# A change to a kernel

A Trainium2 kernel in raw Bass. Each change is traced through the code before it is run; then its result is given, and at the end why.

## The inputs

From the reference program:

~~~python
D_MODEL = 1024
BATCH = 1
SEQ = 512
DEPTH = 2
HEAD_DIM = 64
NSA_HEADS = 8
NSA_KV_GROUPS = 1
NSA_HPG = NSA_HEADS // NSA_KV_GROUPS
SB_HEADS = 4
SB_HEAD_DIM = 128
ROPE_THETA = 500000.0
ROT_DIM = HEAD_DIM // 4
CMP_BLOCK = 32
CMP_STRIDE = 16
CMP_HIDDEN = 256
SEL_BLOCK = 64
SEL_TOP_N = 8
WINDOW = 512
Q_BLOCK = 128
D_FF = 4 * D_MODEL
RMS_EPS = 1e-6
NSA_W = NSA_HEADS * HEAD_DIM
KV_W = NSA_KV_GROUPS * HEAD_DIM
SB_W = SB_HEADS * SB_HEAD_DIM
IN_W = NSA_W + 6 * KV_W + 3 * NSA_HEADS + 3 * SB_W + 2 * D_MODEL
GRID_W = 64
CTX_LEN = 256
N_MIXERS = 2
D_FF_2 = 4 * D_MODEL
N_MOD = 6
NORM_EPS = 1e-6
MLA_HEADS = 8
MLA_NOPE = 128
MLA_ROPE = 64
MLA_V = 128
MLA_Q_RANK = 384
MLA_KV_RANK = 256
ROPE_BASE = 10000.0
GLA_HEADS = 4
GLA_DK = D_MODEL // 2 // GLA_HEADS
GLA_DV = D_MODEL // GLA_HEADS
GLA_GATE_RANK = 16
GLA_TAU = 16.0
GLA_CHUNK = 64
_drawn_inputs = setup_inputs
def setup_inputs(seed=0):
    out = dict(first_inputs(seed))
    for name, value in second_inputs(seed + 1).items():
        if name != "x":
            out[name + "_2"] = value
    return out
def setup_inputs(seed=0):
    import zlib
    import numpy as np
    out = dict(_drawn_inputs(seed))
    spreads = {}
    factors = {'ctx_2': 2.671,
     'norm_g_2': 5.792,
     'mla_g_q_2': 8.0,
     'mla_g_kv_2': 8.0,
     'gla_b_gate_2': 6.349,
     'gla_g_o_2': 8.0}
    for name, (base, spread) in spreads.items():
        noise = np.random.default_rng([zlib.crc32(name.encode()), seed]).standard_normal(out[name].shape)
        drawn = base * np.exp(spread * noise) if base else spread * noise
        out[name] = jnp.asarray(drawn.astype(out[name].dtype))
    for name, factor in factors.items():
        out[name] = (out[name] * factor).astype(out[name].dtype)
    return out
~~~

## The kernel

This version passes the check below. Parts that the changes do not touch are left out, as marked.

~~~python
from contextlib import ExitStack, contextmanager
import numpy as np
import concourse.bass as bass
from concourse import mybir
F32 = mybir.dt.float32
F32R = mybir.dt.float32r
I32 = mybir.dt.int32
U32 = mybir.dt.uint32
ALU = mybir.AluOpType
ACT = mybir.ActivationFunctionType
AX_X = mybir.AxisListType.X
P = 128
D = 1024
KT = D // P
SEQ = 512
CTX = 256
TOK = SEQ + CTX
# ... lines 18 to 22 left out
HEADS = 8
SBH = 4
CMP_T, CMP_S = 32, 16
NC = (SEQ - CMP_T) // CMP_S + 1
NCP = 32
QT = SEQ // P
# ... lines 29 to 41 left out
GH = 4
# ... lines 43 to 65 left out
    same = (r[:, None] // CH) == (r[None, :] // CH)
# ... lines 67 to 77 left out
    tok = np.arange(SEQ)
    row, col = (tok // 64).astype(f), (tok % 64).astype(f)
# ... lines 80 to 90 left out
def load_unit(sp, k, n, src, width=UNIT, it=0, per=0):
# ... lines 92 to 111 left out
        last = pe.matmul(out, wlo, xhi, start=False, stop=stop)
# ... lines 113 to 118 left out
def dense_tile(pe, k, outs, w_tiles, x_hi, x_lo, tok, x_wait=None, rows=None):
# ... lines 120 to 124 left out
        last = mm3(pe, outs, whi, wlo, xs, i == 0, i == len(w_tiles) - 1)
# ... lines 126 to 132 left out
def keep_busy(pe, k, count, bank=4):
    for _ in range(count):
# ... lines 135 to 137 left out
    def __init__(self, k, name, src, kt, tok, bank, it=0, sems=None, adds=None):
        self.k, self.src, self.kt, self.tok, self.bank, self.it = k, src, kt, tok, bank, it
# ... lines 140 to 143 left out
        self.squared, self.summed, self.root, self.column, self.inverse, self.diag, self.spread, self.gathered = self.sems
        self.sums = self.rb = k.ps[:, bank * 512:bank * 512 + tok]
        self.stat, self.nst = k.ps[:, 3584:3584 + self.nt], k.nst
    def at(self, it):
        return Norm(self.k, self.name, self.src, self.kt, self.tok, self.bank, it, self.sems)
    def act_square(self, act, t):
        k, tok = self.k, self.tok
# ... lines 151 to 160 left out
    def act_all(self, act, before=None):
# ... lines 162 to 176 left out
        k, tok = self.k, self.tok
# ... lines 178 to 182 left out
        k, tok = self.k, self.tok
# ... lines 184 to 202 left out
    def act_context_first(self, act, before=None):
# ... lines 204 to 225 left out
    def pe_all(self, pe, before=5):
# ... lines 227 to 256 left out
            dve.tensor_scalar(k.diag[:, j * P:(j + 1) * P], k.c["ident"], self.nst[:, j:j + 1], None,
                              ALU.mult).then_inc(self.diag, 1)
class Normed:
    def __init__(self, k, name, norm, hi, lo, parts):
        self.k, self.norm, self.hi, self.lo, self.parts = k, norm, hi, lo, parts
        self.scaled, self.hi_done, self.lo_done = [k.sem(f"{name}_{s}") for s in ("scaled", "hi_done", "lo_done")]
    def dve(self, dve):
# ... lines 264 to 266 left out
        def lo(t):
            dve.wait_ge(self.hi_done, np_ * (t + 1))
            for c0, w, scale, shift in self.parts:
                src = k.sqt[:, t % 2, c0:c0 + w]
                hi = self.hi[:, t, c0:c0 + w].bitcast(F32)
                dst = self.lo[:, t, c0:c0 + w]
# ... lines 273 to 297 left out
class Residual:
    def __init__(self, k, name, norm, x, parts):
        self.k, self.norm, self.x, self.parts = k, norm, x, parts
        self.scaled, self.even, self.odd = [k.sem(f"{name}_{s}") for s in ("scaled", "even", "odd")]
# ... lines 302 to 316 left out
    def wait(self, e, t):
        e.wait_ge(self.odd if t % 2 else self.even, t // 2 + 1)
# ... lines 319 to 338 left out
    ring, tiles = 4, 2 * UNITS_QKV - 4 + 2 * QT
# ... lines 340 to 343 left out
        def _(sp):
            for n in range(n0 + 2, n0 + UNITS_QKV):
                load_unit(sp, k, n, stream(n))
            for sem in norm.sems:
                sp.sem_clear(sem)
# ... lines 349 to 375 left out
        def _(dve):
            dve.tensor_copy(b.g, b.g_next).then_inc(g_taken, 1)
            dve.wait_ge(g_taken, 1)
            normed.dve(dve)
            for u in range(2, UNITS_QKV):
                split_lo(dve, k, n0 + u)
# ... lines 382 to 417 left out
def stage_rope(nc, k, b):
    turned, half1, half2, rotated = k.sem("rope_turned"), k.sem("rope_cos"), k.sem("rope_sin"), k.sem("rope_done")
    gated, flipped = k.sem("gate_sigmoid"), k.sem("value_flipped")
# ... lines 421 to 423 left out
    with nc.Block() as block:
        @block.sync
        def _(sp):
            for u in range(2):
                sp.dma_start(b.cw[:, u, :], b.cw_src[u]).then_inc(b.cw_loaded[u], 16)
            for c in range(2):
                for r in range(2 if c == 0 else 1):
                    sp.dma_start(b.w2[:, c, :, 64 * r:64 * r + 64],
                                 b.w2_src[c].rearrange("(h p) n -> p h n", p=P)).then_inc(b.small_loaded, 16)
                sp.dma_start(b.pe[:, c, :], b.pe_src[c]).then_inc(b.small_loaded, 16)
            for u in range(2, 4):
                sp.dma_start(b.cw[:, u, :], b.cw_src[u]).then_inc(b.cw_loaded[u], 16)
        @block.tensor
        def _(pe):
            for i, src in enumerate(srcs):
                pe.matmul(k.ps[:, i * 512:(i + 1) * 512], k.c["rope_perm"], src, start=True, stop=True).then_inc(turned, 1)
            for t in range(QT):
                pe.transpose(k.ps[:, 3072 + t * P:3072 + (t + 1) * P], b.vv[:, t * P:(t + 1) * P], k.c["ident"]).then_inc(flipped, 1)
            pe.wait_ge(gated, 1)
            for t in range(QT):
                pe.transpose(k.ps[:, 3584 + t * 24:3584 + (t + 1) * 24], b.gate_t[0:24, t * P:(t + 1) * P],
                             k.c["ident"][0:24, 0:24]).then_inc(flipped, 1)
        @block.gpsimd
        def _(pool):
            for i, src in enumerate(srcs):
                if i >= 2:
                    pool.wait_ge(rotated, i - 1)
                pool.tensor_tensor(k.sqt[:, i % 2, 0:SEQ], src, b.cos, ALU.mult).then_inc(half1, 1)
        @block.vector
        def _(dve):
            for i, dst in enumerate(dsts):
                dve.wait_ge(turned, i + 1)
                if i:
                    dve.wait_ge(rotated, i)
                dve.tensor_tensor(k.acc[:, 0:SEQ], k.ps[:, i * 512:(i + 1) * 512], b.sin, ALU.mult).then_inc(half2, 1)
                dve.wait_ge(half2, i + 1)
                dve.wait_ge(half1, i + 1)
                dve.tensor_tensor(dst, k.acc[:, 0:SEQ], k.sqt[:, i % 2, 0:SEQ], ALU.add).then_inc(rotated, 1)
        @block.scalar
        def _(act):
            act.activation(b.gate_t[0:24, :], b.gate_t[0:24, :], ACT.Sigmoid).then_inc(gated, 1)
            act.wait_ge(flipped, QT)
            act.activation(b.v[:, :, :].rearrange("p a b -> p (a b)"), k.ps[:, 3072:3584], ACT.Copy)
            act.wait_ge(flipped, 2 * QT)
            act.activation(b.gate[:, :, :].rearrange("p a b -> p (a b)"), k.ps[:, 3584:3584 + 96], ACT.Copy)
def stage_compress(nc, k, b):
    added, hidden, gelu, turned, copied, outs_ready = (
        k.sem(f"cmp_{s}") for s in ("pe_added", "hidden", "gelu", "turned", "copied", "out"))
    half = CMP_T // 4
    with nc.Block() as block:
        @block.vector
        def _(dve):
            dve.wait_ge(b.small_loaded, 80)
            for c in range(2):
                view = b.kv_cmp[:, c, :].rearrange("p (c r) -> p r c", r=CMP_S)
                for h in range(2):
                    dve.tensor_tensor(b.blk[:, c, h * half:(h + 1) * half, 0:NC],
                                      view[:, 0:CMP_S:2, h:h + NC],
                                      b.pe[:, c, h * half:(h + 1) * half].unsqueeze(2).to_broadcast([P, half, NC]),
                                      ALU.add).then_inc(added, 1)
        @block.tensor
        def _(pe):
# ... lines 486 to 494 left out
            def turn(c):
# ... lines 496 to 499 left out
                last.then_inc(turned, 1)
# ... lines 501 to 504 left out
            pe.wait_ge(copied, 1)
# ... lines 506 to 508 left out
            pe.wait_ge(copied, 2)
# ... lines 510 to 513 left out
        def _(act):
            for c in range(2):
                act.wait_ge(hidden, c + 1)
                act.activation(b.hid_row[:, c, :], k.ps[0:NC, c * 512:c * 512 + 256], ACT.Gelu_apprx_tanh).then_inc(gelu, 1)
            for c in range(2):
                act.wait_ge(turned, c + 1)
                src = k.ps[:, 1024 + 512 * c:1024 + 512 * c + 2 * NCP].rearrange("p (h c) -> p h c", c=NCP)
                act.activation(b.hid[:, c, :, 0:NC], src[:, :, 0:NC], ACT.Copy).then_inc(copied, 1)
            act.wait_ge(outs_ready, 1)
            act.activation(b.kc[:, 0:NC], k.ps[:, 2048:2048 + NC], ACT.Copy)
            act.wait_ge(outs_ready, 2)
            act.activation(b.vc[0:NC, :], k.ps[0:NC, 2560:2560 + 64], ACT.Copy)
def stage_cmp_attention(nc, k, b):
# ... lines 527 to 532 stand in the diff
        return own, other
    with nc.Block() as block:
        @block.tensor
        def _(pe):
            for t in range(QT):
                for h in range(HEADS):
                    r = slice(64 * (h % 2), 64 * (h % 2) + 64)
                    a = t * 512 + 2048 * (h % 2) + h // 2 * NCP
                    last = pe.matmul(k.ps[:, a:a + NC], b.q[r, h // 2, t * P:(t + 1) * P], b.kc[r, 0:NC],
                                     start=True, stop=True)
                last.then_inc(scored, 1)
            for t in range(QT):
                pe.wait_ge(probs, t // 2 + 1)
                for h in range(HEADS):
                    a = t * 512 + 2048 * (h // 4) + h % 4 * P
                    last = pe.transpose(k.ps[0:NC, a:a + P], b.pc[:, t, h, 0:NC], k.c["ident"])
                last.then_inc(flipped, 1)
        @block.vector
        def _(dve):
            n = 0
            def link(ins):
                nonlocal n
# ... lines 555 to 557 left out
            for br in range(2):
                dve.wait_ge(k_hi, br + 1)
                dve.scalar_tensor_tensor(b.ks_lo[:, br, :], b.kr[:, br, :], K_SCALE, b.ks_hi[:, br, :].bitcast(F32),
                                         ALU.mult, ALU.subtract)
            by_tile = lambda c: k.c[c].rearrange("p (t c) -> p t c", c=NCP)
            def bias_max(half):
                ts = slice(2 * half, 2 * half + 2)
                dve.wait_ge(scored, 2 * half + 2)
# ... lines 566 to 574 left out
                dve.tensor_tensor(s, s, top.unsqueeze(3).to_broadcast([P, 2, HEADS, NC]), ALU.subtract).then_inc(masked, 1)
            def stat(half, i):
                return b.cst[:, i, 2 * HEADS * half:2 * HEADS * (half + 1)].rearrange("p (t h) -> p t h", h=HEADS)
            def normalise(half):
                ts = slice(2 * half, 2 * half + 2)
                dve.wait_ge(expd, half + 1)
                s = b.pc[:, ts, :, 0:NC]
# ... lines 582 to 585 left out
                seen = by_tile("cmpvis")[:, ts, 0].unsqueeze(2).to_broadcast([P, 2, HEADS])
                link(dve.tensor_tensor(stat(half, 3), stat(half, 3), seen, ALU.mult))
                dve.tensor_tensor(s, s, stat(half, 3).unsqueeze(3).to_broadcast([P, 2, HEADS, NC]), ALU.mult).then_inc(probs, 1)
            bias_max(0)
# ... lines 590 to 609 stand in the diff
                act.wait_ge(masked, half + 1)
                s = b.pc[:, 2 * half:2 * half + 2, :, 0:NC]
                act.activation(s, s, ACT.Exp, scale=HD ** -0.5).then_inc(expd, 1)
                split_queries(2 * half)
                split_queries(2 * half + 1)
            for h in range(4, HEADS):
                split_queries(h)
                if h % 2:
                    copy((h - 5) // 2)
            copy(2)
            copy(3)
# ... lines 621 to 628 stand in the diff
                if h:
                    pool.wait_ge(q_lo, h)
# ... lines 631 to 637 stand in the diff
    SCORES, FLIPS, VALUES = 0, 3 * 512, 6 * 512
    P_RING, ST_RING, AHEAD = 6, 8, 3
    def at_step(i):
# ... lines 641 to 648 left out
    with nc.Block() as block:
        @block.tensor
        def _(pe):
            def scores(i):
                u, h, br, t = at_step(i)
                w = (t + 1) * P
                if i >= 3:
                    pe.wait_ge(s["expd"], i - 2)
# ... lines 657 to 659 left out
                pe.matmul(score_tile(i, 0, w), q, b.ks_lo[:, br, 0:w], start=False, stop=True,
                          skip_group_check=True).then_inc(s["scored"], 1)
            def flips(i):
                u, h, br, t = at_step(i)
                pe.wait_ge(s["scaled"], i + 1)
                if i >= 3:
                    pe.wait_ge(s["pt_lo"], i - 2)
                out = flip_tile(i, (t + 1) * P)
                for j in range(t + 1):
                    last = pe.transpose(out[:, j * P:(j + 1) * P], b.p[:, i % P_RING, j * P:(j + 1) * P], k.c["ident"])
                last.then_inc(s["flipped"], 1)
            def values(u, part):
                h, br, j = u // 2, u % 2, QT - 1 - part
                bank = VALUES + (h % 2) * 512
# ... lines 674 to 691 stand in the diff
                if i + AHEAD < STEPS:
                    scores(i + AHEAD)
# ... lines 694 to 701 stand in the diff
                u, h, br, t = at_step(i)
                dve.wait_ge(s["scored"], i + 1)
                dve.tensor_reduce(stat(i, 0), score_tile(i, 0, (t + 1) * P), AX_X, ALU.max,
                                  negate=True).then_inc(s["maxed"], 1)
            def invert(i):
                dve.wait_ge(s["expd"], i + 1)
                dve.reciprocal(stat(i, 2), stat(i, 1)).then_inc(s["inverted"], 1)
            def low(i):
                u, h, br, t = at_step(i)
                w = (t + 1) * P
                hi, lo = (x[:, 0:t + 1, t * P:w] for x in b.pt[u % 2])
                dve.wait_ge(s["pt_hi"], i + 1)
                dve.tensor_tensor(lo, flip_tile(i, w).rearrange("p (j q) -> p j q", q=P), hi.bitcast(F32),
                                  ALU.subtract).then_inc(s["pt_lo"], 1)
            def head_low(h):
                bank, rows = VALUES + (h % 2) * 512, slice(64 * (h % 2), 64 * (h % 2) + 64)
                dve.wait_ge(s["hi_done"], h + 1)
                dve.tensor_tensor(b.onlo[rows, h // 2, :], k.ps[0:64, bank:bank + 512], b.onhi[rows, h // 2, :].bitcast(F32),
                                  ALU.subtract).then_inc(s["lo_done"], 1)
# ... lines 721 to 724 left out
            for i in range(STEPS):
                if i + 2 < STEPS:
                    invert(i + 2)
# ... lines 728 to 735 stand in the diff
            for i in range(STEPS):
                u, h, br, t = at_step(i)
                p = b.p[:, i % P_RING, 0:(t + 1) * P]
                pool.wait_ge(s["inverted"], i + 1)
                pool.tensor_scalar(p, p, stat(i, 2), b.gate[:, t, 3 * h + 1 + br:3 * h + 2 + br], ALU.mult,
                                   ALU.mult).then_inc(s["scaled"], 1)
        @block.scalar
        def _(act):
            def exps(i):
                u, h, br, t = at_step(i)
                w = (t + 1) * P
                act.wait_ge(s["maxed"], i + 1)
                if i >= P_RING:
                    act.wait_ge(s["flipped"], i - P_RING + 1)
                act.activation(b.p[:, i % P_RING, 0:w], score_tile(i, 0, w), ACT.Exp, bias=stat(i, 0),
                               accum_out=stat(i, 1)).then_inc(s["expd"], 1)
            def high(i):
                u, h, br, t = at_step(i)
                w = (t + 1) * P
                act.wait_ge(s["flipped"], i + 1)
                if u >= 2:
                    act.wait_ge(s["summed"], u - 1)
                act.activation(b.pt[u % 2][0][:, 0:t + 1, t * P:w], flip_tile(i, w).rearrange("p (j q) -> p j q", q=P),
# ... lines 759 to 766 stand in the diff
                high(i)
# ... lines 768 to 774 stand in the diff
             "lo_done")
    s = {n: k.sem(f"sb_{n}") for n in names}
    order = list(range(QT))[::-1]
    TOTALS = QT - 1
    with nc.Block() as block:
        @block.sync
        def _(sp):
            for n in range(n0, n0 + 2):
                load_unit(sp, k, n, stream(n))
        @block.gpsimd
        def _(pool):
            pool.memset(b.tot, 0.0).then_inc(s["zeroed"], 1)
            pool.wait_ge(s["zeroed"], 1)
            with pool.Fori(0, SBH) as it:
                for i, j in enumerate(order[:-1]):
                    pool.wait_ge(s["soft"], QT * it + i + 1)
                    if i:
                        pool.wait_ge(s["totals"], TOTALS * it + i)
                    pool.tensor_tensor(b.tot[:, j, j * P:SEQ], b.sp[:, j, j * P:SEQ], b.tot[:, j + 1, j * P:SEQ],
                                       ALU.add).then_inc(s["totals"], 1)
# ... lines 795 to 800 left out
        def masked_scores(pe, H, j):
            pe.matmul(k.ps[:, j * 512:j * 512 + P], k.c["ident"], k.c["sbneg"], start=True, stop=False, skip_group_check=True)
            pe.matmul(k.ps[:, j * 512:j * 512 + SEQ - j * P], b.kst[:, j * P:(j + 1) * P],
                      b.sbq[:, H, j * P:SEQ], start=False, stop=True, skip_group_check=True).then_inc(s["scored"], 1)
        def head(pe, it, last_head):
# ... lines 806 to 823 left out
            last.then_inc(s["summed"], 1)
# ... lines 825 to 831 left out
        def _(pe):
            pe.wait_ge(s["staged"], 1)
            for j in order:
                masked_scores(pe, 0, j)
            keep_busy(pe, k, 12, 5)
            for it in range(SBH):
                head(pe, it, it == SBH - 1)
        @block.vector
        def _(dve):
            for it in range(SBH):
# ... lines 842 to 847 left out
                if it == 0:
# ... lines 849 to 851 left out
                    dve.tensor_tensor(b.early_lo, k.raw[:, n0 % 2, :], b.early_hi.bitcast(F32),
                                      ALU.subtract).then_inc(k.w_lo, 1)
                dve.wait_ge(s["summed"], it + 1)
                dve.tensor_copy(b.oshi[:, it, :], k.ps[:, 2048:2560]).then_inc(s["hi_done"], 1)
                dve.wait_ge(s["hi_done"], it + 1)
# ... lines 857 to 882 left out
        def _(act):
            stage_keys(act, 0)
            with act.Fori(0, SBH - 1) as it:
                head_a(act, it, False)
            head_a(act, SBH - 1, True)
def stage_merge(nc, k, b, stream, n0):
# ... lines 889 to 891 left out
    per = UNITS_MERGE // TURNS
    with nc.Block() as block:
        @block.sync
        def _(sp):
            for n in range(n0 + 2, n0 + UNITS_MERGE + 2):
                load_unit(sp, k, n, stream(n))
# ... lines 898 to 927 left out
        def _(act):
            split_hi(act, k, n0 + 1)
            def turn(it, last_turn):
                for pr in range(PAIRS):
                    base = PAIRS * it + pr
                    for u in range(3):
                        if u < 2:
                            for m in range(2):
# ... lines 936 to 941 left out
                                bank = 5 + m if early else i
# ... lines 943 to 988 left out
def stage_project(nc, k, name, stream, n0, xhi, xlo, y, tok, last_unit, y_norm, split=0, pause=8):
# ... lines 990 to 993 left out
        def _(sp):
            for n in range(n0 + 2, min(n0 + 4 + 2, last_unit)):
                load_unit(sp, k, n, stream(n))
# ... lines 997 to 1009 left out
        def _(dve):
            for u in range(split, 2):
                split_lo(dve, k, n0 + u)
            for j in range(KT):
                y_norm.dve_gather(dve, j)
                if j % 2 and j // 2 + 2 < 5:
                    split_lo(dve, k, n0 + j // 2 + 2)
# ... lines 1017 to 1030 left out
def stage_mlp(nc, k, name, stream, n0, y, hid_hi, hid_lo, tok, post, pre, last_unit, y_norm, post_norm=None,
# ... lines 1032 to 1039 left out
    res = Residual(k, f"{name}_r", n_post, k.x, post)
# ... lines 1041 to 1046 left out
    with nc.Block() as block:
# ... lines 1048 to 1065 left out
        def _(pool):
            res.pool(pool)
            if ada:
                with pool.Fori(0, FF_GROUPS) as it:
                    for j in range(1, KT):
                        pool.wait_ge(m["scaled"], KT * it + j + 1)
                        if j >= 2:
                            pool.wait_ge(m["context"], (KT - 1) * it + j - 1)
                        pool.tensor_tensor(ada.context, ada.context, ada.scaled[:, j % 2, :], ALU.add).then_inc(m["context"], 1)
# ... lines 1075 to 1136 left out
        def _(act):
# ... lines 1138 to 1143 left out
            def scale_rows(it, j):
# ... lines 1145 to 1147 left out
                dst = ada.scaled[:, j % 2, :] if j else ada.context
# ... lines 1149 to 1173 left out
            def take_rows(it):
                act.wait_ge(m["summed"], it + 1)
                act.activation(k.mod[:, bass.ds((FF_GROUPS * ada.layer + it) * 2 * ADA_C, 2 * ADA_C)],
                               k.ps[:, 3584:3584 + 2 * ADA_C], ACT.Copy).then_inc(m["out"], 1)
# ... lines 1178 to 1187 left out
        def _(dve):
# ... lines 1189 to 1193 left out
            def latent_rows(it, j):
# ... lines 1195 to 1199 left out
                else:
                    dve.wait_ge(m["summed"], it)
                    dve.tensor_scalar(ada.latent, ada.raw[0], k.cv[:, 0, 0:1], None, ALU.mult).then_inc(m["latent"], 1)
            def group(it, first, last_group):
                for j in range(T1):
# ... lines 1205 to 1209 left out
                    dve.tensor_tensor(hid_lo[:, j, 0:tok], sq, hid_hi[:, j, 0:tok].bitcast(F32),
                                      ALU.subtract).then_inc(s["hid_lo"], 1)
# ... lines 1212 to 1215 left out
                for j in range(T2):
# ... lines 1217 to 1227 left out
                    if last_group and j:
                        y_norm.dve_gather(dve, j - 1)
                if last_group:
                    y_norm.dve_gather(dve, T2 - 1)
            group(0, True, False)
            with dve.Fori(1, FF_GROUPS - 1) as it:
# ... lines 1234 to 1246 stand in the diff
            if next_unit is not None:
                next_norm.pe_context_first(pe)
            elif next_norm is not None:
                next_norm.pe_all(pe)
        @block.scalar
        def _(act):
            if reset is not None:
                act.wait_ge(reset, 1)
            norm.act_root(act)
            if next_unit is not None:
                next_norm.act_context_first(act, res.wait)
            elif next_norm is not None:
                next_norm.act_all(act, res.wait)
        @block.vector
        def _(dve):
            if reset is not None:
                dve.wait_ge(reset, 1)
            norm.dve_all(dve)
            res.dve(dve)
            if next_unit is not None:
                res.wait(dve, KT - 2)
                res.wait(dve, KT - 1)
# ... lines 1269 to 1274 left out
        def _(pool):
            res.pool(pool)
def stage_rope_tables(nc, k, b, positions, inv_freq, inputs, norm, stream):
# ... lines 1278 to 1283 left out
    with nc.Block() as block:
        @block.sync
        def _(sp):
            sp.dma_start(b.pos_i, positions.partition_broadcast(P)).then_inc(loaded, 16)
            sp.dma_start(b.inv, inv_freq).then_inc(loaded, 16)
            for dst, src in inputs[:2]:
                sp.dma_start(dst, src).then_inc(x_loaded, 16)
            for dst, src in inputs[2:]:
                sp.dma_start(dst, src).then_inc(inputs_loaded, 16)
            for n in range(2):
                load_unit(sp, k, n, stream(n))
            sp.wait_ge(inputs_loaded, 16 * len(inputs[2:]))
        @block.tensor
        def _(pe):
            pe.wait_ge(inputs_loaded, 16 * len(inputs[2:]))
            norm.pe_sum(pe)
            norm.pe_spread(pe)
# ... lines 1301 to 1356 left out
def parts_of(b, layer, norm, tok, shift=None):
    out = []
    for v, (c0, w) in enumerate(((0, SEQ), (SEQ, CTX))):
        if c0 < tok:
            part = (c0, w, b.sc[:, 4 * layer + norm, :, v])
            out.append(part if shift is None else part + (b.mod[:, 6 * layer + shift, :, v],))
    return out
def stage_norm_dense(nc, k, name, stream, n0, n_units, width, cols, out, tok, parts, norm, split=0, after=2, before=None, beyond=0):
    normed = Normed(k, f"{name}_h", norm, k.hhi, k.hlo, parts)
    ready, taken = k.sem(f"{name}_ready"), k.sem(f"{name}_taken")
    ring, per = 4, cols // P
    with nc.Block() as block:
        @block.sync
        def _(sp):
            for n in range(n0 + 2, n0 + n_units + after):
                load_unit(sp, k, n, stream(n))
            for sem in norm.sems:
                sp.sem_clear(sem)
# ... lines 1375 to 1387 left out
        def _(dve):
            if before is not None:
                before(dve)
            if split < min(n_units, 2):
                split_first(dve, k, n0 + split, min(n_units, 2) - split, width)
            normed.dve(dve)
            for u in range(2, n_units + beyond):
                split_lo(dve, k, n0 + u, width)
        @block.scalar
        def _(act):
            normed.act(act)
            for j in range(n_units * per):
                act.wait_ge(ready, j + 1)
                base, _ = tile_out(k, j % ring, tok)
                act.activation(out[:, j, 0:tok], k.ps[:, base:base + tok], ACT.Copy).then_inc(taken, 1)
                if j % per == per - 1 and j // per + 2 < n_units + beyond:
                    split_hi(act, k, n0 + j // per + 2, (ready, j + 1), width)
# ... lines 1405 to 1411 left out
def stage_values(nc, k, b, down, stream, n0):
    halves, added, rounded = k.sem("kr_halves"), k.sem("kr_added"), k.sem("kr_hi")
    ready, hi_done, taken = k.sem("values_ready"), k.sem("values_hi"), k.sem("values_taken")
    raw_hi, raw_lo = k.sem("values_raw_hi"), k.sem("values_raw_lo")
    ring, outs = 4, [(t, g) for t in range(TOK // P) for g in range(2)]
    ckv, src = down[:, 3:5, :], down[:, 5, :]
    by_sin, by_cos = b.kr_sin, b.kr_cos
    low, high = slice(0, 64), slice(64, P)
# ... lines 1420 to 1425 left out
        def _(sp):
            sp.wait_ge(k.w_lo, n0)
            sp.dma_start(b.mraw, stream(n0 + 1)[:, 0:MLA_U]).then_inc(k.w_loaded[(n0 + 1) % 2], 16)
# ... lines 1429 to 1464 left out
        def _(pool):
            pool.tensor_tensor(by_sin, src[high, :], b.axial[high, :], ALU.mult).then_inc(halves, 1)
            pool.tensor_tensor(by_cos, src[low, :], b.axial[low, :], ALU.mult).then_inc(halves, 1)
            pool.wait_ge(halves, 2)
            pool.tensor_tensor(by_cos, by_cos, by_sin, ALU.add).then_inc(added, 1)
# ... lines 1470 to 1533 left out
def stage_latent_attention(nc, k, b, stream, n0):
# ... lines 1535 to 1537 left out
    U = TOK // P
# ... lines 1539 to 1541 left out
    FLIPS, VALUES = 2048, 3072
# ... lines 1543 to 1580 left out
    def turned(i):
        _, w = keys(i % U)
        cols = slice((i % 2) * P, (i % 2) * P + P)
        hi, lo = b.pt[(i // 2) % 2]
        return (k.ps[:, FLIPS:FLIPS + w].rearrange("p (j q) -> p j q", q=P), hi[:, 0:w // P, cols], lo[:, 0:w // P, cols])
    with nc.Block() as block:
        @block.sync
        def _(sp):
            for h in range(1, MH):
                sp.wait_ge(k.w_lo, n0 + h)
                sp.dma_start(b.mraw, stream(n0 + h)[:, 0:MLA_U]).then_inc(k.w_loaded[(n0 + h) % 2], 16)
            sp.wait_ge(s["scored"], STEPS)
            for n in range(n0 + MH, n0 + MH + 2):
                load_unit(sp, k, n, stream(n))
# ... lines 1595 to 1597 left out
        def _(pe):
# ... lines 1599 to 1631 left out
            def values(h, pair):
                k0, w = keys(2 * pair)
                hi, lo = b.pt[(U // 2 * h + pair) % 2]
# ... lines 1635 to 1639 left out
                for j in range(n):
                    t = k0 // P + j
                    vhi, vlo = k.hhi[:, h, t * P:(t + 1) * P], k.hlo[:, h, t * P:(t + 1) * P]
# ... lines 1643 to 1662 left out
        def _(dve):
# ... lines 1664 to 1694 left out
            def low(i):
                src, hi, lo = turned(i)
                dve.wait_ge(s["pt_hi"], i + 1)
                dve.tensor_tensor(lo, src, hi.bitcast(F32), ALU.subtract).then_inc(s["pt_lo"], 1)
# ... lines 1699 to 1730 left out
        def _(pool):
            for i in range(STEPS):
                p = probs(i)
                pool.wait_ge(s["inverted"], i + 1)
                pool.tensor_scalar(p, p, stat(i, 2), k.c["ones"][:, 0:1], ALU.mult, ALU.mult).then_inc(s["scaled"], 1)
        @block.scalar
        def _(act):
# ... lines 1738 to 1760 left out
            def high(i):
                src, hi, lo = turned(i)
# ... lines 1763 to 1793 left out
def stage_gla(nc, k, b, a, stream, n0, normed):
# ... lines 1795 to 1821 left out
    with nc.Block() as block:
# ... lines 1823 to 1952 left out
        def _(pe):
            unit_ready(pe, k, QK0)
            keep_busy(pe, k, 8, 4)
            low, queries, keys = (unit_tiles(k, n0, 0, KT, P, 0), unit_tiles(k, QK0, 0, KT, P, 0),
# ... lines 1957 to 2066 left out
        def _(dve):
            normed.dve(dve)
            split_lo(dve, k, V)
            gate_bias(dve, 0)
            dve.wait_ge(s["reset"], 2)
            with dve.Fori(0, LAST) as it:
                turn_v(dve, it, False)
            turn_v(dve, LAST, True)
# ... lines 2075 to 2085 left out
        def turn_a(act, it, last_turn):
# ... lines 2087 to 2127 left out
            for t in range(2):
                act.activation(b.of[:, t, :], k.ps[:, PS_O[t]:PS_O[t] + 512], ACT.Copy).then_inc(s["o_out"], 1)
# ... lines 2130 to 2134 left out
            for t in range(2):
                act.wait_ge(s["value"], 2 * it + t + 1)
                act.activation(b.o_hi[:, t, :], b.of[:, t, :], ACT.Copy).then_inc(s["hi_done"], 1)
            if not last_turn:
                take_k(act, it + 1)
                split_hi(act, k, V + 4, (s["projected"], P0 + 9), it=it, per=4)
                act.wait_ge(s["lo_done"], 2 * it + 2)
# ... lines 2142 to 2144 left out
        def _(act):
            normed.act(act)
            act.wait_ge(s["low_out"], 1)
            for c0, w, at in LOW_AT:
                act.activation(b.lr[:, c0:c0 + w], k.ps[:, at:at + w], ACT.Copy).then_inc(s["low"], 1)
# ... lines 2150 to 2156 left out
def second_block(nc, k, a, b):
    at = k.at
# ... lines 2159 to 2189 left out
    with k.sem_scope():
        n = stage_mlp(nc, k, "mlp0", stream, n, y, hid_hi, hid_lo, TOK, parts_of(b, 0, 1, TOK), parts_of(b, 0, 2, TOK, 3), UNITS_2,
                      mlp_norm, mla_norm)
        stage_residual(nc, k, "mlp0r", y, TOK, parts_of(b, 0, 3, TOK), mlp_norm, gate_norm, units=((n, 1024), (n + 1, UNIT)))
    c = Bag()
    c.g_o = b.g_o
    low = at("gate_low", [P, 1, TOK], F32, 114)
    c.lr = low[:, 0, :]
    c.q, c.k, c.v = at("gla_q", [P, SEQ], F32, 117), at("gla_k", [P, TOK], F32, 119), at("gla_v", [P, 6, 256], F32, 122)
    c.sr, c.ke, c.of = at("silu_r", [P, 2, SEQ], F32, 128), at("k_end", [P, 2, TOK], F32, 132), at("gla_o", [P, 2, SEQ], F32, 132)
# ... lines 2200 to 2202 left out
    c.reset, c.y = at("chunk_reset", [P, TOK], F32, 156), at("y3", [P, KT, SEQ], F32, 159)
    c.w2s, c.bias, c.decay = at("gate2", [64, P], F32, 59.25), at("gate_bias", [P, 2], F32, 59.8125), at("decay", [P, 2, 12], F32, 59.875)
    c.o_norm = Norm(k, "o_norm", k.ps[:, 2048:3072].rearrange("p (t q) -> p t q", q=SEQ), 2, SEQ, 1)
    n = stage_gla(nc, k, c, a, stream, n, Normed(k, "gate1_h", gate_norm, k.hhi, k.hlo, parts_of(b, 1, 0, TOK, 0)))
# ... lines 2207 to 2213 stand in the diff
    a["axial"] = axial_table()
    a["cvec"] = np.stack([col(g["c_2"][0]), col(g["c_ctx_2"])], 2)
    a["ada_b"] = np.ascontiguousarray(g["ada_b_2"].reshape(ADA_TURNS, KT, P).transpose(2, 0, 1))
# ... lines 2217 to 2222 left out
    out.append(units(np.concatenate([g["mla_w_dq_2"][0], dkv, dkv[:, 256 + partner]], 1), KT, 256, U_DOWN))
    uq, ukv = g["mla_w_uq_2"][0], g["mla_w_ukv_2"][0]
    out.append(units(np.concatenate([ukv[:, 256 * h + P:256 * (h + 1)] for h in range(MH)], 1), 2, 1024, 1))
    for h in range(MH):
        q, kv = uq[:, 192 * h:192 * (h + 1)], ukv[:, 256 * h:256 * (h + 1)]
        row = np.concatenate([units(q[:, :P], 3, P, 1), units(np.concatenate([q[:, P:], q[:, P + partner]], 1), 3, P, 1),
                              units(kv[:, :P], 2, P, 1)], 2)
# ... lines 2230 to 2249 left out
    low = np.zeros((GH, 64, P), w2.dtype)
# ... lines 2251 to 2258 left out
def first_block(nc, k, a):
    at = k.at
# ... lines 2261 to 2280 left out
    b.kc, b.vc = at("kc", [P, NCP], F32, 155.5), at("vc", [NCP, 64], F32, 155.75)
    half = CMP_T // 2
    b.w2, b.pe = at("w2", [P, 2, 2, P], F32, 156), at("pe", [P, 2, half], F32, 158)
# ... lines 2284 to 2295 stand in the diff
    b.onhi, b.onlo = at("on_hi", [P, 4, SEQ], F32R, 191), at("on_lo", [P, 4, SEQ], F32R, 199)
    b.sp, b.tot, b.a = at("sp", [P, QT, SEQ], F32, 121), at("tot", [P, QT + 1, SEQ], F32, 129), at("sba", [P, QT, SEQ], F32, 139)
    b.kst, b.vst = at("kst", [P, SEQ], F32, 147), at("vst", [P, QT, P], F32, 149)
# ... lines 2299 to 2308 left out
    ada.scaled = at("ada_scaled", [P, 2, ADA_W], F32, 183)
    y = at("y1", [P, KT, SEQ], F32, 161)
    hid_hi, hid_lo = at("hid_hi1", [P, 4, SEQ], F32R, 129), at("hid_lo1", [P, 4, SEQ], F32R, 137)
    with nc.Fori(0, DEPTH) as layer, k.sem_scope():
        stream = lambda n: a["stream"][layer * UNITS_1 + n]
        ada.layer, ada.src = layer, lambda n: a["ada_w"][layer, n]
# ... lines 2315 to 2332 left out
        reset = k.sem("ffr_reset")
        def prefetch(sp):
            for sem in (*k.w_loaded, k.w_hi, k.w_lo):
                sp.sem_clear(sem)
            sp.sem_inc(reset, 1)
# ... lines 2338 to 2341 left out
            for dst, src in loads:
                sp.dma_start(dst, src).then_inc(small_loaded, 16)
# ... lines 2344 to 2350 left out
    at = k.at
# ... lines 2352 to 2354 left out
def build(nc, a):
    with ExitStack() as es:
        k = Bag()
        k.scope = (es, [])
        def sem(name):
            stack, sems = k.scope
            sems.append(stack.enter_context(nc.semaphore(name)))
            return sems[-1]
# ... lines 2363 to 2370 left out
                    def _(sp):
                        for s in [*k.scope[1], *more]:
                            if s not in cleared:
                                sp.sem_clear(s)
# ... lines 2375 to 2381 left out
        k.sem, k.sem_scope = sem, sem_scope
        k.w_loaded = [sem(f"w_loaded{i}") for i in range(2)]
        k.w_hi, k.w_lo = sem("w_hi"), sem("w_lo")
        k.ps = es.enter_context(nc.psum_tensor("ps", [P, 4096], F32))[:]
        origin = -(-nc.sbuf_base // 32) * 32
        def at(name, shape, dt, kb):
            return nc.alloc_sbuf_tensor_at(name, shape, dt, offset=origin + int(kb * 1024))[:]
        k.at, k.rings = at, {}
        k.consts = consts = at("consts", [P, len(CONSTS) * P], F32, 0)
        k.c = {n: consts[:, i * P:(i + 1) * P] for i, n in enumerate(CONSTS)}
# ... lines 2392 to 2395 left out
        k.nst, k.root = at("norm_stat", [P, 8], F32, 59), k.acc[0:1, :]
        k.tiny = at("tiny", [P, 1], F32, 207.75)
# ... lines 2398 to 2409 stand in the diff
def units(w, kt, cols, n):
    w = np.concatenate([w, np.zeros((w.shape[0], n * cols - w.shape[1]), w.dtype)], 1) if w.shape[1] < n * cols else w
    return w.reshape(kt, P, n, cols).transpose(2, 1, 0, 3).reshape(n, P, kt * cols)
def mlp_units(w1, w2):
    out = []
    for g in range(FF_GROUPS):
        out.append(units(w1[:, 512 * g:512 * (g + 1)], KT, 256, 2))
        out.append(units(w2[512 * g:512 * (g + 1)], 4, 512, 2))
    return np.concatenate(out)
def stream_1(w_in, w_nsa_o, w_sb_o, w_out, w_ff1, w_ff2):
    pad = np.zeros((D, 104), w_in.dtype)
    qkv = np.concatenate([w_in[:, :920], pad, w_in[:, 920:2456]], 1)
    out = [units(qkv, KT, 256, UNITS_QKV)]
# ... lines 2423 to 2459 left out
~~~

## The check

Each version is built for the chip and then run in the instruction-level simulator with its race detector on. The run must end, and the outputs must be finite and agree with the reference within bounds. A version can fail by a data race, a semaphore race, a deadlock, NaN or inf, wrong values, a read of memory that it has not written, or a refusal by the build. The simulator fills memory that was never written with NaN and refuses most reads of bytes that still belong to an earlier tile.

## Change 1, to the kernel above

~~~diff
--- before.py
+++ after.py
@@ -527,6 +527,12 @@
     scored, masked, expd, probs, flipped, chain = (
         k.sem(f"ca_{s}") for s in ("scored", "masked", "exp", "probs", "flipped", "chain"))
     q_hi, q_lo, k_hi, v_hi, v_lo = (k.sem(f"ca_{s}") for s in ("q_hi", "q_lo", "k_hi", "v_hi", "v_lo"))
+    copied = k.sem("ca_copied")
+    low = slice(NCP, NCP + NC)
+    def turned(t, g, rows):
+        a = t * 512 + 2048 * g
+        return (b.pct[rows, 4 * g:4 * g + 4, t * P:(t + 1) * P],
+                k.ps[0:NC, a:a + 512].rearrange("p (h q) -> p h q", q=P))
     K_SCALE = HD ** -0.5
     def head_rows(h):
         own, other = slice(64 * (h % 2), 64 * (h % 2) + 64), slice(64 - 64 * (h % 2), P - 64 * (h % 2))
@@ -590,20 +596,28 @@
             bias_max(1)
             normalise(0)
             normalise(1)
+            for t in range(QT):
+                for g in range(2):
+                    dve.wait_ge(copied, 2 * t + g + 1)
+                    dst, src = turned(t, g, low)
+                    hi, _ = turned(t, g, slice(0, NC))
+                    dve.tensor_tensor(dst, src, hi.bitcast(F32), ALU.subtract)
         @block.scalar
         def _(act):
             def copy(t):
                 act.wait_ge(flipped, t + 1)
                 for g in range(2):
-                    a = t * 512 + 2048 * g
-                    act.activation(b.pct[0:NC, 4 * g:4 * g + 4, t * P:(t + 1) * P],
-                                   k.ps[0:NC, a:a + 512].rearrange("p (h q) -> p h q", q=P), ACT.Copy)
+                    dst, src = turned(t, g, slice(0, NC))
+                    act.activation(dst, src, ACT.Copy).then_inc(copied, 1)
             def split_queries(h):
                 own, _ = head_rows(h)
                 act.activation(b.qs[own, h, :], b.qr[own, h // 2, :], ACT.Copy).then_inc(q_hi, 1)
             for br in range(2):
                 act.activation(b.ks_hi[:, br, :], b.kr[:, br, :], ACT.Copy, scale=K_SCALE).then_inc(k_hi, 1)
-            act.activation(b.vhi, b.v, ACT.Copy).then_inc(v_hi, 1)
+            by_branch = b.v.rearrange("p t (r d) -> p t r d", d=64)
+            act.activation(b.vp[:, :, :, 0:64], by_branch, ACT.Copy).then_inc(v_hi, 1)
+            act.activation(b.vcp[0:NC, 0:64], b.vc[0:NC, :], ACT.Copy).then_inc(v_hi, 1)
+            act.activation(b.vcp[low, 0:64], b.vc[0:NC, :], ACT.Copy).then_inc(v_hi, 1)
             act.activation(b.identr, k.c["ident"], ACT.Copy)
             act.activation(b.causalr, k.c["causal"], ACT.Copy)
             for half in range(2):
@@ -621,8 +635,14 @@
         @block.gpsimd
         def _(pool):
             pool.wait_ge(v_hi, 1)
-            pool.tensor_tensor(b.vlo, b.v, b.vhi.bitcast(F32), ALU.subtract).then_inc(v_lo, 1)
-            pool.wait_ge(v_lo, 1)
+            pool.tensor_tensor(b.vp[:, :, :, 64:P], b.v.rearrange("p t (r d) -> p t r d", d=64),
+                               b.vp[:, :, :, 0:64].bitcast(F32), ALU.subtract).then_inc(v_lo, 1)
+            pool.wait_ge(v_hi, 3)
+            for n, rows in enumerate((slice(0, NC), low)):
+                pool.wait_ge(v_lo, n + 1)
+                pool.tensor_tensor(b.vcp[rows, 64:P], b.vc[0:NC, :], b.vcp[0:NC, 0:64].bitcast(F32),
+                                   ALU.subtract).then_inc(v_lo, 1)
+            pool.wait_ge(v_lo, 3)
             for h in range(HEADS):
                 own, other = head_rows(h)
                 pool.wait_ge(q_hi, h + 1)
@@ -631,7 +651,8 @@
                 pool.tensor_tensor(b.qs[other, h, :], b.qr[own, h // 2, :], b.qs[own, h, :].bitcast(F32),
                                    ALU.subtract).then_inc(q_lo, 1)
 def stage_causal_attention(nc, k, b):
-    names = ("scored", "maxed", "expd", "inverted", "scaled", "flipped", "pt_hi", "pt_lo", "summed", "hi_done", "lo_done")
+    names = ("scored", "maxed", "expd", "inverted", "scaled", "flipped", "pt_hi", "pt_lo", "summed", "rounded", "folded",
+             "hi_done", "lo_done")
     s = {n: k.sem(f"sa_{n}") for n in names}
     UNITS = 2 * HEADS
     STEPS = UNITS * QT
@@ -674,18 +695,23 @@
                 if br == 0 and part == 0:
                     if h >= 2:
                         pe.wait_ge(s["lo_done"], h - 1)
-                    pe.matmul(k.ps[0:64, bank:bank + 512], b.vc[0:NC, :], b.pct[0:NC, h, :], start=True, stop=True)
+                    pe.matmul(k.ps[:, bank:bank + 512], b.vcp[0:NC, :], b.pct[0:NC, h, :], start=True, stop=True)
+                    pe.matmul(k.ps[:, bank:bank + 512], b.vcp[NCP:NCP + NC, :], b.pct[NCP:NCP + NC, h, :], start=False,
+                              stop=True, skip_group_check=True)
                 if part == 0:
                     pe.wait_ge(s["pt_lo"], QT * (u + 1))
-                out = k.ps[0:64, bank + j * P:bank + 512]
+                out = k.ps[:, bank + j * P:bank + 512]
                 hi, lo = b.pt[u % 2]
-                vhi, vlo = b.vhi[:, j, 64 * br:64 * br + 64], b.vlo[:, j, 64 * br:64 * br + 64]
-                pe.matmul(out, vhi, hi[:, j, j * P:SEQ], start=False, stop=True, skip_group_check=True)
-                pe.matmul(out, vlo, hi[:, j, j * P:SEQ], start=False, stop=True, skip_group_check=True)
-                last = pe.matmul(out, vhi, lo[:, j, j * P:SEQ], start=False, stop=True,
+                pe.matmul(out, b.vp[:, j, br, :], hi[:, j, j * P:SEQ], start=False, stop=True, skip_group_check=True)
+                last = pe.matmul(out, b.vp[:, j, br, :], lo[:, j, j * P:SEQ], start=False, stop=True,
                                  skip_group_check=True)
                 if j == 0:
                     last.then_inc(s["summed"], 1)
+            def fold(h):
+                bank = VALUES + (h % 2) * 512
+                pe.wait_ge(s["rounded"], h + 1)
+                pe.matmul(k.ps[0:64, bank:bank + 512], b.identr[64:P, 64:P], b.low_half[64:P, :], start=False, stop=True,
+                          skip_group_check=True).then_inc(s["folded"], 1)
             for i in range(AHEAD):
                 scores(i)
             for i in range(STEPS):
@@ -694,8 +720,11 @@
                 flips(i)
                 if i >= QT + 1:
                     values((i - QT - 1) // QT, (i - QT - 1) % QT)
+                if i % (2 * QT) == QT + 2 and i > 2 * QT:
+                    fold(i // (2 * QT) - 1)
             for i in range(STEPS, STEPS + QT + 1):
                 values((i - QT - 1) // QT, (i - QT - 1) % QT)
+            fold(HEADS - 1)
         @block.vector
         def _(dve):
             def top(i):
@@ -728,8 +757,9 @@
                 if i + AHEAD < STEPS:
                     top(i + AHEAD)
                 low(i)
-                if i % (2 * QT) == QT + 2 and i > 2 * QT:
-                    head_low(i // (2 * QT) - 1)
+                if i % (2 * QT) == 0 and i > 2 * QT:
+                    head_low(i // (2 * QT) - 2)
+            head_low(HEADS - 2)
             head_low(HEADS - 1)
         @block.gpsimd
         def _(pool):
@@ -759,8 +789,12 @@
                                ACT.Copy).then_inc(s["pt_hi"], 1)
             def head_high(h):
                 bank, rows = VALUES + (h % 2) * 512, slice(64 * (h % 2), 64 * (h % 2) + 64)
+                act.wait_ge(s["folded"], h + 1)
+                act.activation(b.onhi[rows, h // 2, :], k.ps[0:64, bank:bank + 512], ACT.Copy).then_inc(s["hi_done"], 1)
+            def round_low(h):
+                bank = VALUES + (h % 2) * 512
                 act.wait_ge(s["summed"], 2 * h + 2)
-                act.activation(b.onhi[rows, h // 2, :], k.ps[0:64, bank:bank + 512], ACT.Copy).then_inc(s["hi_done"], 1)
+                act.activation(b.low_half[64:P, :], k.ps[64:P, bank:bank + 512], ACT.Copy).then_inc(s["rounded"], 1)
             for i in range(AHEAD):
                 exps(i)
             for i in range(STEPS):
@@ -768,7 +802,10 @@
                 if i + AHEAD < STEPS:
                     exps(i + AHEAD)
                 if i % (2 * QT) == QT + 1 and i > 2 * QT:
+                    round_low(i // (2 * QT) - 1)
+                if i % (2 * QT) == QT + 3 and i > 2 * QT:
                     head_high(i // (2 * QT) - 1)
+            round_low(HEADS - 1)
             head_high(HEADS - 1)
 def stage_stick_breaking(nc, k, b, stream, n0):
     names = ("zeroed", "staged", "scored", "absd", "expd", "logd", "soft", "totals", "weighed", "weights", "values", "summed", "hi_done",
@@ -1234,13 +1271,21 @@
                 group(it, False, False)
             group(FF_GROUPS - 1, False, True)
     return last_u
-def stage_residual(nc, k, name, y, tok, post, norm, next_norm=None, next_unit=None, prefetch=None, reset=None, units=()):
+def stage_residual(nc, k, name, y, tok, post, norm, next_norm=None, next_unit=None, prefetch=None, reset=None, units=(), store=None):
     res = Residual(k, f"{name}_r", norm, k.x, post)
     with nc.Block() as block:
         if prefetch is not None:
             @block.sync
             def _(sp):
                 prefetch(sp)
+        if store is not None:
+            stored = k.sem(f"{name}_stored")
+            @block.sync
+            def _(sp):
+                for t in range(KT):
+                    res.wait(sp, t)
+                    sp.dma_start(store[:, t, :], k.x[:, t, 0:SEQ]).then_inc(stored, 16)
+                sp.wait_ge(stored, 16 * KT)
         @block.tensor
         def _(pe):
             norm.pe_spread(pe)
@@ -2207,7 +2252,7 @@
     hid_hi, hid_lo = at("hid_hi3", [P, 4, SEQ], F32R, 114), at("hid_lo3", [P, 4, SEQ], F32R, 122)
     y_norm = Norm(k, "mlp1_norm", c.y, KT, SEQ, 5)
     n = stage_mlp(nc, k, "mlp1", stream, n, c.y, hid_hi, hid_lo, SEQ, parts_of(b, 1, 1, SEQ), parts_of(b, 1, 2, SEQ, 3), UNITS_2, y_norm)
-    stage_residual(nc, k, "mlp1r", c.y, SEQ, parts_of(b, 1, 3, SEQ), y_norm)
+    stage_residual(nc, k, "mlp1r", c.y, SEQ, parts_of(b, 1, 3, SEQ), y_norm, store=a["out"])
     assert n == UNITS_2
 def second_arrays(g, a):
     col = lambda v: np.ascontiguousarray(v.reshape(-1, P).T)
@@ -2284,12 +2329,12 @@
     b.blk = at("blk", [P, 2, half, NCP], F32, 159)
     b.hid_row, b.cw = at("cmp_hid_row", [NC, 2, 256], F32, 163), at("cmp_w1", [P, UNITS_CMP, UNIT], F32, 175)
     b.hid = at("cmp_hid", [P, 2, 2, NCP], F32, 171)
-    b.pct = at("pct", [NCP, HEADS, SEQ], F32, 157)
+    b.pct, b.vcp = at("pct", [2 * NCP, HEADS, SEQ], F32R, 157), at("vc_pack", [2 * NCP, P], F32R, 156)
     b.cst, b.sst = at("cst", [P, 4, QT * HEADS], F32, 173), at("sst", [P, 8, 3], F32, 173.5)
     b.identr, b.causalr = at("ident_r", [P, P], F32R, 174), at("causal_r", [P, P], F32R, 174.5)
     b.pc = at("pc", [P, QT, HEADS, NCP], F32, 175)
     b.qs, b.ks_hi, b.ks_lo = at("q_split", [P, HEADS, SEQ], F32R, 31), at("k_hi", [P, 2, SEQ], F32R, 129), at("k_lo", [P, 2, SEQ], F32R, 133)
-    b.vhi, b.vlo = at("v_hi", [P, QT, P], F32R, 137), at("v_lo", [P, QT, P], F32R, 139)
+    b.vp, b.low_half = at("v_pack", [P, QT, 2, P], F32R, 137), at("low_half", [P, SEQ], F32R, 149)
     b.p = at("p", [P, 6, SEQ], F32, 47)
     b.pt = [(at("pt_hi0", [P, QT, SEQ], F32R, 121), at("pt_lo0", [P, QT, SEQ], F32R, 141)),
             (at("pt_hi1", [P, QT, SEQ], F32R, 175), at("pt_lo1", [P, QT, SEQ], F32R, 183))]
@@ -2398,12 +2443,6 @@
         k.cv, k.mod = at("cvec", [P, KT, 2], F32, 59.25), at("mod", [P, ADA_TURNS * KT * 2], F32, 207)
         second = first_block(nc, k, a)
         second_block(nc, k, a, second)
-        stored = sem("stored")
-        with nc.Block() as block:
-            @block.sync
-            def _(sp):
-                sp.dma_start(a["out"], k.x[:, :, 0:SEQ]).then_inc(stored, 16)
-                sp.wait_ge(stored, 16)
 def feature_major(t):
     n, d = t.shape
     return np.ascontiguousarray(t.T.reshape(d // P, P, n).transpose(1, 0, 2))
~~~

### Trace

1. The diff, hunk by hunk.
- Compressed attention, setup: semaphore `copied`, `low = slice(32, 63)` (`NC` = 480/16+1 = 31), helper `turned` over `b.pct` and banks t + 4g.
- DVE, ACT: eight DVE subtractions into `pct[32:63]`. `copy` increments `copied`. `vp` and `vcp` replace `vhi`.
- Pool: low halves of `vp` and `vcp`, `v_lo` up to 3.
- Causal attention, PE: semaphores `rounded` and `folded`, two `vcp` matmuls, 128-row outputs, `fold`.
- Causal attention, DVE and ACT: `head_low` later, `round_low` new, `head_high` after `folded`.
- `stage_residual`: optional `store`, one DMA per feature tile. The final call passes `a["out"]`.
- Addresses: `pct` on 64 partitions, `vcp` at 156, `vp` at 137, `low_half` at 149. The old final store block goes.

2. Compressed probabilities. `copy(t)` waits `flipped` ≥ t+1, then increments `copied` for g=0 and g=1. DVE waits 2t+g+1: 1 for (0,0), 5 for (2,0), 8 for (3,1). Could DVE and ACT meet in one bank? DVE reads bank t+4g only after ACT's copy from that bank has completed, and ACT does not return to it. PE's later transposes go to other t. No cycle either: both `probs` increments precede the DVE loop.

3. Operands of that subtraction: PSUM rows 0:31, SBUF rows 0:31, output rows 32:63. There is only one PSUM tensor and only one SBUF tensor, so the two-SBUF-input hang rule does not apply. The output has no increment, but its readers are PE instructions in the next block, and nothing later in this block reads it.

4. `vp` and `vcp`. ACT makes `v_hi` = 1 after `vp[..., 0:64]`, 2 after `vcp[0:31, 0:64]`, 3 after `vcp[32:63, 0:64]`. Pool waits 1, writes `vp[..., 64:128]` (`v_lo`=1), waits 3, writes `vcp[0:31, 64:128]` (2), then `vcp[32:63, 64:128]` (3). It reads hi from `vcp[0:31, 0:64]`, complete at 2. Every element of the 31 rows in both groups is written. Row 31 and row 63 are not, and the matmuls slice `0:NC` and `NCP:NCP+NC`, so they are not read.

5. Addresses. `vcp` takes 512 bytes at 156, inside `w2` (156 to 158). `w2` is loaded in `stage_rope` and belongs to compression, which is over, so no value older than `w2` can be waiting there. `pct` is 8·512·4 = 16 KiB, 157 to 173, and `cst` starts at 173. `vp` is 4 KiB, 137 to 141, the space of the old pair. `low_half` is 149 to 151; `pt_lo0` ends at 149. `vst` also starts at 149 and belongs to stick-breaking, whose `staged` keys come in that stage. Some other allocations are left out, so nothing more is claimed of them.

6. Arithmetic of the packed values. The output rows 0:64 hold hi(v) times p, rows 64:128 hold lo(v) times p. `round_low` moves the latter to SBUF, and `identr[64:P, 64:P]` is an identity block, so `fold` adds row 64+m to row m. The compressed part adds hi and lo of `pct` in the same manner. With `start=True` only on the first `vcp` matmul, which covers 128 rows and 512 columns, all later matmuls accumulate. The values intended are right.

7. Causal waits, first trip. h=0 uses PE i=5 to 12, with `summed` = 2 at i=12. ACT at i=13 does `round_low(0)` (needs 2). PE at i=14 runs `scores(17)`, `flips(14)`, `values`, then `fold(0)` (needs `rounded` 1). ACT at i=15 does `head_high(0)` (needs `folded` 1). DVE at i=16 does `head_low(0)`. PE at i=21 starts h=2 in the same bank and waits `lo_done` ≥ 1. Does ACT at i=13 need PE past i=14? `high(13)` needs `flipped` 14 and `exps(16)` needs `scored` 17 through DVE, both from PE i=13. No cycle.

8. Middle and end. h=6 begins at PE i=53 and needs `lo_done` 5, given at DVE i=48. h=7 begins at i=61 and needs 6, given at i=56. `round_low(6)` is i=61, `fold(6)` i=62, `head_high(6)` i=63. Then `round_low(7)` needs `summed` 16 from PE's tail, `fold(7)` needs 8, and DVE finishes heads 6 and 7. `low_half` is rewritten at ACT i=21 only after ACT itself waited for `folded` 1. No deadlock, no overwrite.

9. Bank ownership between engines: scores use banks 0 to 2, flips 3 to 5, values 6 and 7. ACT reads bank 6 after `summed`, PE folds into it after `rounded`, ACT reads again after `folded`, DVE after `hi_done`, PE starts anew after `lo_done`. No two engines meet.

10. Two TensorE writes to one bank. The new pair is
`b.vcp[0:NC, :], b.pct[0:NC, h, :], start=True` and
`b.vcp[NCP:NCP + NC, :], b.pct[NCP:NCP + NC, h, :], start=False`.
Both write `k.ps[:, bank:bank + 512]`, bank 6 for h=0. The first has K=31 at partition 0, the second K=31 at partition 32: row groups 0 and 1. Does queue order separate them? The Trainium skill, TensorE page, says matmuls in distinct row groups run concurrently, starting about 4 ns apart. They complete in order, but their streams of 512 columns overlap.

11. The Trainium skill, PSUM page, says different row tiles cannot access one bank at the same time, that software must synchronise them, and that such writes into one bank and quadrant raise a collision at four or more columns. Here there are 512 columns in all four quadrants, and no instruction or wait stands between the two. In contrast, the compressed scores put rows 0:64 and 64:128 in different banks by `2048 * (h % 2)`. The old code had one 31-row matmul followed by 128-row ones, which share row group 0 with it.

12. `fold` is a 64-row matmul at row 64. Its wait on `rounded` follows ACT's read, itself after `summed`, so the bank's earlier matmuls are complete. The next write to that bank is behind `lo_done`. This one closes.

13. The store. SP waits `even` or `odd` ≥ t//2+1 per tile, the same test that the next norm's readers use, then sends `x[:, t, 0:512]`. Eight DMAs make 128, and the only wait is for 128, so no partial count is used. The incrementing lines of `Residual` are left out; `wait` itself states the count. `prefetch` is absent in this call, so SP has one body.

14. Weighing. Values, counts, liveness and the cross-engine orders hold. The one conflict is the pair of row tiles into bank 6 at h=0, repeated per head. It is a rule of the chip; whether the simulator models overlap between two TensorE instructions is not shown, so some chance of a pass remains. The forecast is a PSUM bank conflict at the two `vcp` matmuls.

Verdict before the run: it fails with a data race (chance of passing: 45 in 100).

### Result

The version failed with a data race.

~~~text
PsumBankConflict: PSUM bank conflict (core 0): PE WRITE(ps) and the earlier PE WRITE(ps) both use PSUM bank 6, partitions 0-31, and nothing orders them: the earlier instruction is PE instruction #773 and engine PE is only synchronized with PE instructions through #755. PSUM collision: two Tensor Engine matmuls from different row tiles (stationary operands at SBUF partitions 0 and 32, tiling mode 32x128) write the same PSUM bank quadrant (partitions 0-127 and 0-127) without ordering. The PE array runs different row tiles of one tiling mode concurrently; on trn2 this is NRT error 1004 (PSUM_COLLISION) at 4 or more fp32 columns per matmul and silently wrong sums at 1-2 columns.
Prior Instruction I-1690 :  PE Matmult out=[dt.float32@ps_set+3072:[[4096, 128], [1, 512]]] in=[dt.float32r@pct_270_set:[[4096, 31], [1, 512]], dt.float32r@vc_pack_271_set:[[128, 31], [1, 128]]] start_tensor_calc=True stop_tensor_calc=True tile_size=(32, 128) tile_position=(0, 0) 
Current Instruction I-1691 :  PE Matmult out=[dt.float32@ps_set+3072:[[4096, 128], [1, 512]]] in=[dt.float32r@pct_270_set+131072:[[4096, 31], [1, 512]], dt.float32r@vc_pack_271_set+4096:[[128, 31], [1, 128]]] start_tensor_calc=False stop_tensor_calc=True tile_size=(32, 128) tile_position=(32, 0) 
~~~

## Trying a fix

Steps 10 and 11 found it: I-1690 and I-1691 are the `vcp` pair, tile positions (0, 0) and (32, 0), in bank 6. A repair can order the pair by completion; a wait between them keeps the packing, while one joint matmul would read unwritten row 31.

~~~diff
--- before.py
+++ after.py
@@ -653,5 +653,5 @@
 def stage_causal_attention(nc, k, b):
     names = ("scored", "maxed", "expd", "inverted", "scaled", "flipped", "pt_hi", "pt_lo", "summed", "rounded", "folded",
-             "hi_done", "lo_done")
+             "hi_done", "lo_done", "seeded")
     s = {n: k.sem(f"sa_{n}") for n in names}
     UNITS = 2 * HEADS
@@ -696,7 +696,9 @@
                     if h >= 2:
                         pe.wait_ge(s["lo_done"], h - 1)
-                    pe.matmul(k.ps[:, bank:bank + 512], b.vcp[0:NC, :], b.pct[0:NC, h, :], start=True, stop=True)
-                    pe.matmul(k.ps[:, bank:bank + 512], b.vcp[NCP:NCP + NC, :], b.pct[NCP:NCP + NC, h, :], start=False,
-                              stop=True, skip_group_check=True)
+                    pe.matmul(k.ps[:, bank:bank + 512], b.vcp[NCP:NCP + NC, :], b.pct[NCP:NCP + NC, h, :], start=True,
+                              stop=True).then_inc(s["seeded"], 1)
+                    pe.wait_ge(s["seeded"], h + 1)
+                    pe.matmul(k.ps[:, bank:bank + 512], b.vcp[0:NC, :], b.pct[0:NC, h, :], start=False, stop=True,
+                              skip_group_check=True)
                 if part == 0:
                     pe.wait_ge(s["pt_lo"], QT * (u + 1))
~~~

The row-32 matmul now opens the bank and raises `seeded` on completion; the row-0 matmul waits for h + 1, one increment per head. The exchange leaves a row-0 tile before the 128-row matmuls, the neighbours the passing kernel had. The wait needs nothing later, so no cycle arises. Risks are one more semaphore and faults past instruction #773 in `fold`, the late `head_low` or the store, which the trace found sound. Chance of passing: 82 in 100.

The patched version passed the check.

The run confirms the pass: the wait on `seeded` orders the pair by completion, and the fault is cured, though the patched version was not run on a chip. The packing stays; the overlap of the two compressed matmuls is given up. Exchanging their order was not tested apart from the wait. Ordering the pair is not the only repair: one matmul over both row groups would also do, if row 31 of `pct` and `vcp` were first written with finite values whose products are zero.

## Why change 1 failed

The deciding rule is in the message and in the Trainium skill's PSUM page: different row tiles may not write one bank at the same time, and software must order them. Before the change, a head's compressed values came from one matmul at partition 0, so no second row tile wrote that bank in this stage. A run of the failing version on the chip would go wrong: the page records error 1004 at four or more columns.

The trace in hindsight. The forecast before the first run was right, and steps 10 and 11 decided it. The doubt in step 14, whether the simulator models overlap of two TensorE instructions, is settled: its race detector refuses the unordered pair. Recounting steps 7 and 8 gives the same values: `fold(0)` at i=14, `head_low(4)` at i=48, `head_low(5)` at i=56. The patched version keeps `fold`, the packed `vp` and the per-tile store, so the closings of steps 7, 8, 12 and 13 stand as far as the check goes. Step 13 rested on the left-out lines of `Residual`, and step 5 left other allocations open.

To carry over. When two matmuls of one tiling mode use different row tiles, whether or not they belong to one contraction, check whether they write the same PSUM bank and quadrant without a completion wait between them. If they are merged instead, check that the padding rows are written and add nothing to the sum.
